# A change to a kernel

A Trainium2 kernel in raw Bass. Each change is traced through the code before it is run; then its result is given, and at the end why.

## The inputs

From the reference program:

~~~python
D_MODEL = 1024
BATCH = 1
SEQ = 1024
DEPTH = 1
DEC_BATCH = 8
DEC_SEQ = 8
PAST_LEN = 2048
PAGE_SIZE = 128
N_HEADS = 8
HEAD_DIM = 64
ATT_WIDTH = N_HEADS * HEAD_DIM
IDX_HEADS = 8
IDX_DIM = 64
TOPK_MAX = 256
Q_BLOCK = 128
HG_HEADS = 4
HG_DK = 128
HG_DV = 128
HG_QK_WIDTH = HG_HEADS * HG_DK
HG_WIDTH = HG_HEADS * HG_DV
HG_CHUNK = 64
PLE_DIM = 256
RMS_EPS = 1e-6
IN_SPLITS = (ATT_WIDTH, ATT_WIDTH, ATT_WIDTH, ATT_WIDTH, IDX_HEADS * IDX_DIM, IDX_DIM, IDX_HEADS, HG_QK_WIDTH, HG_QK_WIDTH, HG_WIDTH, HG_WIDTH, D_MODEL, D_MODEL)
N_IN = sum(IN_SPLITS)
kernel_name = "hybrid_dsa_hgrn2_gated_merge_step"
_drawn_inputs = setup_inputs
def setup_inputs(seed: int = 0) -> dict:
    key = jax.random.key(seed)
    ks = jax.random.split(key, 24)
    n_pages = PAST_LEN // PAGE_SIZE
    n_used = DEC_BATCH * n_pages
    n_phys = n_used + n_used // 4
    def nrm(k, shape, scale):
        return jax.random.normal(k, shape, jnp.float32) * scale
    perm = jax.random.permutation(ks[0], n_phys)
    page_table = perm[:n_used].reshape(DEC_BATCH, n_pages).astype(jnp.int32)
    lb_noise = nrm(ks[1], (DEPTH + 1, HG_QK_WIDTH), 0.3)
    hgrn_lb_logits = lb_noise.at[DEPTH].add(1.0)
    return {
        "x_prompt": nrm(ks[2], (BATCH, SEQ, D_MODEL), 1.0),
        "x_sample": nrm(ks[3], (DEC_BATCH, DEC_SEQ, D_MODEL), 1.0),
        "p_prompt": nrm(ks[4], (DEPTH, BATCH, SEQ, PLE_DIM), 1.0),
        "p_sample": nrm(ks[5], (DEPTH, DEC_BATCH, DEC_SEQ, PLE_DIM), 1.0),
        "cache_k": nrm(ks[6], (DEPTH, n_phys, PAGE_SIZE, N_HEADS, HEAD_DIM), 1.0),
        "cache_v": nrm(ks[7], (DEPTH, n_phys, PAGE_SIZE, N_HEADS, HEAD_DIM), 1.0),
        "cache_kidx": nrm(ks[8], (DEPTH, n_phys, PAGE_SIZE, IDX_DIM), 1.0),
        "state_hgrn": nrm(ks[9], (DEPTH, DEC_BATCH, HG_HEADS, HG_DK, HG_DV), 0.5),
        "page_table": page_table,
        "g_pre": 1.0 + nrm(ks[10], (DEPTH, D_MODEL), 0.05),
        "g_post": 1.0 + nrm(ks[11], (DEPTH, D_MODEL), 0.05),
        "w_in": nrm(ks[12], (DEPTH, D_MODEL, N_IN), D_MODEL ** -0.5),
        "hgrn_lb_logits": hgrn_lb_logits,
        "hgrn_norm_g": 1.0 + nrm(ks[13], (DEPTH, HG_DV), 0.05),
        "w_branch_a": nrm(ks[14], (DEPTH, ATT_WIDTH, D_MODEL), ATT_WIDTH ** -0.5),
        "w_branch_b": nrm(ks[15], (DEPTH, HG_WIDTH, D_MODEL), HG_WIDTH ** -0.5),
        "w_out": nrm(ks[16], (DEPTH, D_MODEL, D_MODEL), D_MODEL ** -0.5),
        "w_ple_gate": nrm(ks[17], (DEPTH, D_MODEL, D_MODEL), D_MODEL ** -0.5),
        "w_ple_proj": nrm(ks[18], (DEPTH, PLE_DIM, D_MODEL), PLE_DIM ** -0.5),
    }
def setup_inputs(seed=0):
    import zlib
    import numpy as np
    out = dict(_drawn_inputs(seed))
    spreads = {}
    factors = {}
    for name, (base, spread) in spreads.items():
        noise = np.random.default_rng([zlib.crc32(name.encode()), seed]).standard_normal(out[name].shape)
        drawn = base * np.exp(spread * noise) if base else spread * noise
        out[name] = jnp.asarray(drawn.astype(out[name].dtype))
    for name, factor in factors.items():
        out[name] = (out[name] * factor).astype(out[name].dtype)
    return out
~~~

## The kernel

This version passes the check below. Parts that the changes do not touch are left out, as marked.

~~~python
import concourse.bass as bass
from concourse import mybir
from contextlib import ExitStack
fp32 = mybir.dt.float32
bf16 = mybir.dt.bfloat16
f32r = mybir.dt.float32r
i32 = mybir.dt.int32
u8 = mybir.dt.uint8
ALU = mybir.AluOpType
ACT = mybir.ActivationFunctionType
AX = mybir.AxisListType
P = 128
D = 1024
KD = D // P
SEQ, BS, TS = 1024, 8, 8
NS = BS * TS
NT = SEQ + NS
QT = SEQ // P
TILES = QT + 1
H, HD = 8, 64
AW = H * HD
HP = AW // P
TOPK = 256
FIRST_SEL = TOPK // P
HH = 4
PAST, PAGE = 2048, 128
NPG = PAST // PAGE
SK = PAST + NS
# ... lines 29 to 32 left out
WC = 256
NW = 2
TC = 384
LEVELS = 7
# ... lines 37 to 41 left out
def hybrid_layer(nc, x_p, x_s, p_p, p_s, ck, cv, cki, st, pt, g_pre, g_post, w_in, lbl, hg_g, w_a, w_b, w_o,
                 w_pg, w_pp, y_p, y_s, k_p, v_p, ki_p, s_p, k_s, v_s, ki_s, s_s):
    with ExitStack() as ctx:
        WORDS = 53210
        base = -(-nc.sbuf_base // 64) * 64
        places = []
        def place_at(a, words):
            assert a + words <= WORDS, a + words
            pad = a % 8
            places.append(nc.alloc_sbuf_tensor_at(f"buf{len(places)}", [P, pad + words], fp32,
                                                  offset=base + 4 * (a - pad)))
# ... lines 53 to 55 left out
        def take(words):
            a = top[0]
            top[0] += words
            return place_at(a, words)
        ident = take(128)
        ones = take(128)
        LEVELM = top[0]
# ... lines 63 to 69 stand in the diff
        epst = take(1)
        hgg = take(1)
        lbl_t = take(8).rearrange("p (r h) -> p r h", r=2)
        lb = take(HH)
        omlb = take(HH)
        pt_sb = take(NPG * BS).bitcast(i32)
        ss = take(TILES)
        rs = take(TILES * 2)
        stat = take(5)
        neg_half = take(1)
        lm_f = take(P)
        def rounded(name, start, k, n):
            t = nc.alloc_sbuf_tensor_at(name, [P, k * n], f32r, offset=base + 4 * start)
            return t[:, :].rearrange("p (k n) -> p k n", k=k)
        take(-top[0] % 16)
        HN = top[0]
        take(KD * NT)
        hn_lo = rounded("hn_lo", HN, KD, NT)
        Y = top[0]
        hn_hi = rounded("hn_hi", Y, KD, NT)
        take(KD * NT)
# ... lines 91 to 93 left out
        take(4 * KD * WC)
        W0 = top[0]
        wbuf = [take(KD * WC).rearrange("p (k n) -> p k n", k=KD) for _ in range(NW)]
# ... lines 97 to 105 left out
        NXB = 6
# ... lines 107 to 116 left out
        mb_s = xm(SK // 2).bitcast(bf16)
# ... lines 118 to 140 left out
        NJ = QT - FIRST_SEL + 1
# ... lines 142 to 146 left out
        qz_at = ZS + n_isc + 2 * SK + 7 * NJ + 7
# ... lines 148 to 152 left out
        qiS = xq(HP * NS).rearrange("p (k t) -> p k t", k=HP)
        pgi = [xq(4 * 64).rearrange("p (g d) -> p g d", g=4) for _ in range(NPI)]
        xq = at(ZS + n_isc + SK + 7 * NJ)
        both = xq(2 * SK)
        junk, cums = both[:, 0:SK], both[:, SK:2 * SK]
        more = xq(SK // 2).bitcast(bf16)
        qT = at(Z)(HP * NT).rearrange("p (k t) -> p k t", k=HP)
        attT = qT
        assert HP * NT <= 5 * NT
        xq = at(ZS)
        KT = xq(HP * NT).rearrange("p (k t) -> p k t", k=HP)
        VN = xq(TILES * AW).rearrange("p (i n) -> p i n", i=TILES)
        KN = VN
        NPP, PTC = 3, 2
        xf = at(Y)
        Pp = [xf(SEQ) for _ in range(NPP)]
        PTp = [xf(SEQ).rearrange("p (j t) -> p j t", t=P) for _ in range(2)]
        KTb = [xf(HP * 512).rearrange("p (k t) -> p k t", k=HP) for _ in range(2)]
        PTs = [xf(512).rearrange("p (j t) -> p j t", j=4) for _ in range(PTC)]
        Psm = xf(SK)
        outm = xf(P)
        mx, nm, rsum, rinv = [xf(4) for _ in range(4)]
        smx, srs, (snm, sri) = xf(8), xf(2), [xf(1) for _ in range(2)]
        n_near = (Z - Y - 3 * SEQ - 2 * SEQ - 2 * HP * 512 - PTC * 512 - SK - P - 28) // AW
        near = [xf(AW) for _ in range(n_near)]
        NPB = NPG + 1
# ... lines 179 to 185 stand in the diff
        C = HH * P
        def four(a):
            return a.rearrange("p (h t) -> p h t", h=HH)
        dec, hv = KT, VN
        xg = at(HN)
        hq = xg(HH * NT).rearrange("p (k t) -> p k t", k=HH)
# ... lines 192 to 196 left out
        KdN = [four(xd(C)) for _ in range(2)]
        S = [four(xd(C)) for _ in range(2)]
# ... lines 199 to 202 left out
        G = [dec] + [None] * LEVELS
        for l in list(range(3, LEVELS + 1)) + [1, 2]:
# ... lines 205 to 207 left out
        S0 = [four(xh(C)) for _ in range(2)]
        hvm = [xh(C) for _ in range(2)]
        S1 = [four(xh(C)) for _ in range(2)]
        xs_ = at(HN)
        sg = [xs_(NT) for _ in range(2)]
        gt = [xs_(NT) for _ in range(2)]
        att_lo, att_hi = rounded("att_lo", Z, HP, NT), rounded("att_hi", Y + HH * NT, HP, NT)
        o_lo, o_hi = rounded("o_lo", Y, HH, NT), rounded("o_hi", HN + 4 * NT, HH, NT)
        NGL = 3
        xn = at(ZS + HP * NT + TILES * AW)
        gl = [xn(NT) for _ in range(NGL)]
# ... lines 219 to 223 left out
        UN = [xo(D) for _ in range(4)] + [xo2(D) for _ in range(4)] + [xp(D)]
# ... lines 225 to 230 left out
        NPT = 4
# ... lines 232 to 257 left out
        t_slots("qi", w_in, KD, O_QI, AW)
        segment("idx")
        t_slots("hv", w_in, KD, O_HV, AW)
        t_slots("ma", w_in, KD, O_MA, 3 * D // 4)
        NOVER = len(slots) - mark
        t_slots("ga", w_in, KD, O_GA, AW)
        t_slots("hg", w_in, KD, O_HG, AW)
        t_slots("hq", w_in, KD, O_HQ, AW)
        t_slots("hf", w_in, KD, O_HF, AW)
# ... lines 267 to 269 left out
        t_slots("q", w_in, KD, O_Q, AW)
        n_slots("k", w_in, O_K, AW)
        segment("qk")
        n_slots("v", w_in, O_V, AW)
        segment("v")
        SPLIT = len(units)
        for kind, mat in (("ya", w_a), ("yb", w_b)):
            for c in range(0, D, WC):
                t_slots(kind, mat, HP, c, WC, c // P)
        segment("merge")
        UO = len(units)
        for mat in (w_o, w_pg):
            for c in range(0, D, WC):
                units.append((mat, KD, c, WC))
        FREED_BY_ACT = {"ki", "q", "k", "v", "hq", "hf", "hv", "ga", "hg", "ma", "mb"}
        slab, n_slabs = {}, 0
# ... lines 286 to 291 stand in the diff
            kind = slots[n][0]
            kept_rows += [(n, "hk"), (n, "f")] if kind == "hf" else [(n, kind)]
        NK = len(kept_rows)
        SILU = ("ga", "hg", "hq")
        unit_end = {s_[2]: n for n, s_ in enumerate(slots)}
        NMS = 2 * KD
        tail_steps = [("norm", 0), ("mix", 0), ("norm", 1), ("mix", 1), ("norm", 2), ("mix", 2), ("norm", 3), ("mix", 3),
# ... lines 299 to 304 left out
        back = [slab["ga"] + k for k in range(HP)]
        gate_no = {}
        for kind, x in tail_steps:
# ... lines 308 to 479 left out
        HUGE = 3.0e38
# ... lines 481 to 508 left out
        def sem(name):
            if name not in made:
                made[name] = ctx.enter_context(nc.semaphore(name))
            return made[name]
# ... lines 513 to 522 left out
        def ring_kept(e):
            return sem(f"ring2_kept_{keeper(e)}"), kept_no[e]
        def serial(eng):
            count = {}
            def run(ins, s_, wait=True):
                count[s_.name] = count.get(s_.name, 0) + 1
                ins.then_inc(s_, 1)
                if wait:
                    eng.wait_ge(s_, count[s_.name])
# ... lines 532 to 541 stand in the diff
                c = x // 4
# ... lines 543 to 550 stand in the diff
                    run(copy(PTs[x % PTC], o), done)
                else:
                    run(copy(PTs[x % PTC][0:NS, 0, :], o[0:NS, 0, :]), done)
            elif kind == "T":
                nj = min(4, att_steps[a][0] + 1 - 4 * x)
                run(copy(PTp[a % 2][:, 4 * x:4 * x + nj, :], o.rearrange("p (j t) -> p j t", t=P)[:, 0:nj, :]), done)
            elif kind == "A":
                i, k = att_pairs[a]
                run(copy(attT[:, k, P * i:P * i + P], o[:, 0:P]), done)
            else:
                run(copy(attT[:, :, SEQ + TS * a:SEQ + TS * a + TS],
                         o[:, 0:HP * TS].rearrange("p (k q) -> p k q", k=HP)), done)
        def page_load(eng, dst, cache, b, g, s_):
            r = eng.value_load(pt_sb[0:1, b * NPG + g:b * NPG + g + 1], min_val=0, max_val=cache.shape[1] - 1)
            eng.dma_start(dst, cache[0][bass.ds(r, 1), :, :, :].rearrange("a p h d -> p (a h d)")).then_inc(s_, 16)
        def idx_load(eng, x, own, name):
# ... lines 567 to 569 left out
            if x >= NPI:
                eng.wait_ge(sem("ring_full"), idx_ring["T", x - NPI] + 1)
            for g in own[x % 2]:
                col = b * NPG + 4 * c + g
                r = eng.value_load(pt_sb[0:1, col:col + 1], min_val=0, max_val=cki.shape[1] - 1)
                eng.dma_start(pgi[x % NPI][:, g, :], cki[0][bass.ds(r, 1), :, :].rearrange("a p d -> p (a d)"))\
# ... lines 576 to 585 left out
        def _(sp):
# ... lines 587 to 591 left out
            def x_load(i):
                if i >= NXB:
                    sp.wait_ge(sem("x_turned"), i - NXB + 1)
                sp.dma_start(xt[i % NXB][0:rows_of(i), :], x_rows(i)).then_inc(sem(f"row_load{i % NXB}"), 16)
            x_load(0)
            sp.dma_start(gpre, g_pre[0:1, :].broadcast_to([P, D])).then_inc(sem("g_rows_load"), 16)
# ... lines 598 to 654 left out
            for b in range(NGB):
                sp.wait_ge(sem(f"gate_stored{b}"), 16 * len(range(b, NK, NGB)))
            for x in range(2):
                page_load(sp, kpage[x], ck, 0, x, sem(f"kpage_load{x}"))
            for n in (seg["qk"][1] - 1, seg["qk"][1] - 2):
                sp.wait_ge(*freed(n))
# ... lines 661 to 667 stand in the diff
                        continue
                    if n >= NKP:
                        sp.wait_ge(sem("ring2_full"), ring_no["K", (n - NKP) // NPG, (n - NKP) % NPG] + 1)
                    page_load(sp, kpage[n % NKP], ck, b, x, sem(f"kpage_load{n % NKP}"))
                    if n == NKP - 1:
                        for n_ in (seg["v"][1] - 1, seg["v"][1] - 2):
# ... lines 674 to 676 left out
                if (kind, x) == ("S", 0) and b >= BS - HH:
# ... lines 678 to 680 left out
            sp.wait_ge(sem("ring2_full"), ring_no["S", BS - 1, n_pch - 1] + 1)
# ... lines 682 to 684 left out
            sp.wait_ge(sem("ring2_full"), len(ring_no))
# ... lines 686 to 690 left out
            def gates_to(m):
                nonlocal ngl
                for g in range(ngl, min(m, len(back))):
                    if g >= NGL:
                        u = g - NGL + 1
                        sp.wait_ge(*((sem("att_gated"), u) if u <= HP else (sem("gate_used"), u - HP)))
# ... lines 697 to 719 left out
            sp.wait_ge(sem("merged"), NMS)
            def p_load(i):
                src = p_p[0, 0, P * i:P * i + P, :] if i < QT else p_s[0].rearrange("b t d -> (b t) d")
                sp.dma_start(ptile[i % NPT][0:rows_of(i), :], src).then_inc(sem(f"row_load{i % NPT}"), 16)
            for i in range(NPT):
                p_load(i)
            sp.dma_start(gpost, g_post[0:1, :].broadcast_to([P, D])).then_inc(sem("g_rows_load"), 16)
            units_to(UO + 3)
            for i in range(NPT, TILES):
                sp.wait_ge(sem("p_turned"), i - NPT + 1)
# ... lines 730 to 750 left out
        def _(pool):
            run = serial(pool)
            s_ = sem("consts")
            run(nc.gpsimd.memset(ident, 0.0), s_)
            run(nc.gpsimd.affine_select(out=ident, in_=ident, compare_op=ALU.not_equal, fill=1.0, base=0,
                                        pattern=[[-1, P]], channel_multiplier=1), s_)
            run(nc.gpsimd.memset(epst, EPS), sem("first_consts"))
            ns = 0
            def split_to(m):
                nonlocal ns
                for u in range(ns, min(m, len(units))):
# ... lines 762 to 766 left out
                    run(nc.gpsimd.tensor_copy(hi, raw), s_)
                    step = 2 if w == WC else kc
                    for k in range(0, kc, step):
                        ks = slice(k, k + step)
                        run(nc.gpsimd.tensor_tensor(lo[:, ks], raw[:, ks], hi[:, ks].bitcast(fp32), ALU.subtract),
                            s_ if k + step < kc else sem("w_split"))
                ns = max(ns, m)
            split_to(2)
            run(nc.gpsimd.memset(ones, 1.0), s_)
            run(nc.gpsimd.memset(neg_half, -0.5), s_)
            def mask(view, tests):
                run(nc.gpsimd.memset(view, 1.0), s_)
                for base, cm, pattern in tests:
                    run(nc.gpsimd.affine_select(out=view, in_=view, compare_op=ALU.is_ge, fill=0.0, base=base,
                                                pattern=pattern, channel_multiplier=cm), s_)
            run(nc.gpsimd.memset(q_eq, 0.0), s_)
            for d in range(-7, 8):
                run(nc.gpsimd.affine_select(out=q_eq, in_=q_eq, compare_op=ALU.not_equal, fill=1.0, base=8 * d,
                                            pattern=[[-1, NS]], channel_multiplier=1), s_)
            for k in range(HP):
                mask(head_of[32 * k:32 * k + 32].rearrange("p (h d) -> p h d", h=2),
                     [(0, 1, [[-TS, 2], [0, HD]]), (TS - 1, -1, [[TS, 2], [0, HD]])])
            run(nc.gpsimd.memset(row_of, 0.0), s_)
            for h in range(2):
                run(nc.gpsimd.affine_select(out=row_of, in_=row_of, compare_op=ALU.not_equal, fill=1.0,
# ... lines 792 to 802 stand in the diff
            for x in range(NPI):
                idx_load(pool, x, POOL_PAGES, "idx_pages_pool")
            for at_, (kind, x, part) in enumerate(mixed):
                if kind == "T":
                    idx_load(pool, x + NPI, POOL_PAGES, "idx_pages_pool")
                elif kind == "D" and (x[1], part[0]) == (0, 0):
# ... lines 809 to 814 left out
                elif kind == "I":
                    i = idx_steps[x][0]
                    if x + 1 == NI or idx_steps[x + 1][0] != i:
                        pool.wait_ge(sem("idx_summed"), x + 1)
                        v = isc_p[:, ioff[i] + P * i:ioff[i] + P * (i + 1)]
                        run(nc.gpsimd.affine_select(out=v, in_=v, compare_op=ALU.is_ge, fill=FLOOR, base=0,
                                                    pattern=[[-1, P]], channel_multiplier=1), sem("idx_masked"))
            pool.wait_ge(sem("idx_sample_kept"), 5)
            v = isc_s[0:NS, PAST:SK]
            run(nc.gpsimd.affine_select(out=v, in_=v, compare_op=ALU.is_ge, fill=FLOOR, base=0,
                                        pattern=[[-1, NS]], channel_multiplier=1), sem("idx_masked"))
            run(nc.gpsimd.affine_select(out=v.rearrange("p (b q) -> p b q", b=BS),
                                        in_=v.rearrange("p (b q) -> p b q", b=BS), compare_op=ALU.is_ge, fill=FLOOR,
                                        base=TS - 1, pattern=[[TS, BS], [0, TS]], channel_multiplier=-1),
                sem("idx_masked"))
            pool.wait_ge(sem("stored"), 16 * 2)
            for i in range(FIRST_SEL):
                v = mb_p[:, moff[i]:moff[i + 1]]
                run(nc.gpsimd.memset(v, 0.0), s_)
                run(nc.gpsimd.affine_select(out=v, in_=v, compare_op=ALU.is_ge, fill=-BIG, base=P * i,
                                            pattern=[[-1, P * (i + 1)]], channel_multiplier=1),
                    s_ if i < FIRST_SEL - 1 else sem("causal_bias"))
            n_silu = 0
            for g, (n, kind) in enumerate(kept_rows):
# ... lines 839 to 841 left out
                if kind in SILU:
                    pool.wait_ge(*freed(n))
                    run(nc.gpsimd.tensor_tensor(gb[g % NGB], gb[g % NGB], zt[n_silu % 2], ALU.mult), sem("gate_silu"))
                    n_silu += 1
            split_to(SPLIT)
            for l in range(LEVELS):
# ... lines 848 to 853 left out
                run(nc.gpsimd.affine_select(out=right, in_=right, compare_op=ALU.is_ge, fill=0.0, base=0,
                                            pattern=[[-blk, nb], [0, half]], channel_multiplier=1), s_)
                run(nc.gpsimd.affine_select(out=right, in_=right, compare_op=ALU.is_ge, fill=0.0, base=half - 1,
                                            pattern=[[blk, nb], [0, half]], channel_multiplier=-1), s_)
# ... lines 858 to 861 left out
            pool.wait_ge(sem("topk_bias"), NJ)
            pool.wait_ge(sem("ring2_full"), ring_no["K", 0, 7] + 1)
            for n in range(BS * NPG):
                if n >= NVP:
                    pool.wait_ge(sem("vpage_used"), n - NVP + 1)
                page_load(pool, vpage[n % NVP], cv, n // NPG, n % NPG, sem(f"vpage_load{n % NVP // 2}"))
            pool.wait_ge(sem("hg_decay_rows"), 16 * HH)
            for l in range(LEVELS):
                if l >= 1:
                    pool.wait_ge(sem("hg_decay"), l)
                for g in groups_at(l):
                    pool.wait_ge(sem("hg_pairs"), pair_no[l, groups[g][1] - 1] + 1)
                    kl = side(hk, g, l, False)
                    run(nc.gpsimd.tensor_tensor(kl, kl, decay(g, l, True), ALU.mult), sem("hg_keys"))
            for k in range(HP):
                pool.wait_ge(sem(f"gate_load{k % NGL}"), 16 * (k // NGL + 1))
                run(nc.gpsimd.tensor_tensor(attT[:, k, :], attT[:, k, :], gl[k % NGL], ALU.mult), sem("att_gated"))
# ... lines 879 to 905 left out
        def _(pe):
            mm = nc.tensor.matmul
# ... lines 908 to 1002 left out
            def first_turns(r):
# ... lines 1004 to 1013 left out
                else:
                    pe.wait_ge(sem("ring_free"), 3)
                    o = ring()
                    mm(o[0:NS, 0:NS], rep_h[0:H, :], wT[0:H, :], start=True, stop=True).then_inc(sem("ring_full"), 1)
            for kind, x, part in mixed:
# ... lines 1019 to 1051 left out
                elif kind == "W":
# ... lines 1053 to 1056 left out
                    pe.wait_ge(sem("smp_ring_free"), smp_no["S", x] + 1)
# ... lines 1058 to 1079 left out
            def scores_of_two(m):
# ... lines 1081 to 1084 left out
                for c in range(0, nk, 512):
                    w = min(512, nk - c)
                    if c:
                        for e in borrowed[m]:
                            pe.wait_ge(*ring_kept(e))
# ... lines 1090 to 1095 left out
            def ring2(e):
                if e in after_bias:
                    pe.wait_ge(sem("att_max"), after_bias[e])
                if before_in_bank[e]:
                    pe.wait_ge(*ring_kept(before_in_bank[e]))
                return ring_bank(e)
            pe.wait_ge(sem("topk_bias"), NJ)
            for e in plan:
# ... lines 1104 to 1106 left out
                elif kind == "T":
# ... lines 1108 to 1112 left out
                    last.then_inc(sem("ring2_full"), 1)
                elif kind == "A":
                    for t_ in (turns(2 * b), turns(2 * b + 1)):
                        for t__ in t_:
                            pe.wait_ge(*ring_kept(t__))
                    o, (i, k) = ring2(e), att_pairs[b]
                    for j in range(i + 1):
                        for h in range(2):
                            last = mm(o[64 * h:64 * h + 64, 0:P], VN[:, j, HD * (2 * k + h):HD * (2 * k + h) + HD],
                                      PTp[h][:, j, :], start=j == 0, stop=j == i, skip_group_check=True)
                    last.then_inc(sem("ring2_full"), 1)
                elif kind == "K":
                    n = b * NPG + x
                    pe.wait_ge(sem(f"kpage_load{n % NKP}"), 16 * (n // NKP + 1))
                    o = ring2(e).rearrange("p (k t) -> p k t", k=HP)
                    for k in range(HP):
                        last = tr(o[:, k, :], kpage[n % NKP][:, P * k:P * k + P], ident)
                    last.then_inc(sem("ring2_full"), 1)
                elif kind == "S":
                    c, w = chunks_s[x]
                    if x < 4:
                        for g in range(4 * x + 2, 4 * x + 4):
                            pe.wait_ge(*ring_kept(("K", b, g)))
                    if b == 0 and x == 0:
                        pe.wait_ge(sem("queries_spread"), 1)
# ... lines 1138 to 1148 stand in the diff
                    o = ring2(e).rearrange("p (j t) -> p j t", t=P)
                    for j in range(4 * x, min(4 * x + 4, NPB)):
                        w = P if j < NPG else NS
                        last = tr(o[0:w, j - 4 * x, :], Psm[:, P * j:P * j + w], ident)
                    last.then_inc(sem("ring2_full"), 1)
                elif kind == "V":
                    if b >= 1 and x == 0:
                        pe.wait_ge(sem("smp_outm"), b)
                    pe.wait_ge(*ring_kept(("P", b, x)))
                    for j in range(4 * x, min(4 * x + 4, NPB)):
# ... lines 1159 to 1161 left out
                        for k in range(HP):
                            r = P if j < NPG else NS
                            v_ = vpage[n % NVP] if j < NPG else VN[0:NS, QT, :]
                            last = mm(bank(7)[32 * k:32 * k + 32, 0:P], PTs[x % PTC][0:r, j - 4 * x, 32 * k:32 * k + 32],
                                      v_[0:r, P * k:P * k + P], start=j == 0, stop=j == NPG, skip_group_check=True)
                        last.then_inc(sem("vpage_used") if j < NPG else sem("smp_pv"), 1)
                elif kind == "O":
                    pe.wait_ge(sem("smp_outm"), b + 1)
                    mm(ring2(e)[:, 0:HP * TS], outm, row_of, start=True, stop=True).then_inc(sem("ring2_full"), 1)
            for e in latest.values():
                pe.wait_ge(*ring_kept(e))
            pe.wait_ge(sem("hg_rows"), 16 * 2 * HH)
            def pairs(l, i):
# ... lines 1175 to 1179 left out
                for h in range(HH):
                    last = mm(o[0:r, h, 0:r], hk[:, h, t], hq[:, h, t], start=True, stop=True)
# ... lines 1182 to 1232 left out
            def sample_state(b):
                pe.wait_ge(sem(f"state_load{b % 2}"), 16 * (b // 2 + 1))
                o = four(bank(0))
                for h in range(HH):
                    last = mm(o[:, h, TS * b:TS * b + TS], S0[b % 2][:, h, :],
                              hq[:, h, SEQ + TS * b:SEQ + TS * b + TS], start=False, stop=b == BS - 1,
                              skip_group_check=True)
# ... lines 1240 to 1274 left out
            pe.wait_ge(sem("att_split"), HP)
# ... lines 1276 to 1288 left out
            def done(last, n, u, s_):
                if n % TILES == TILES - 1:
                    last.then_inc(sem("unit_used"), 1)
                else:
                    last.then_inc(s_, 1)
            def high(k):
                return mix_hi[k // 4][:, k % 4, :]
            def product(o, x, wt, i, ks, w, t0=0, first=True, final=True):
                terms = [(x[0], wt[0]), (x[0], wt[1]), (x[1], wt[0])]
                steps = [(k, x_, w_) for k in ks for x_, w_ in terms]
                for m, (k, x_, w_) in enumerate(steps):
                    last = mm(o, x_(k)[:, P * i:P * i + rows_of(i)], w_[:, k, t0:t0 + w], start=first and m == 0,
# ... lines 1301 to 1304 left out
            def out_u(c, i, ks):
# ... lines 1306 to 1308 left out
                    if n >= 4:
                        pe.wait_ge(sem("u_kept"), n - 3)
                o = bank(4 + n % 4)[0:rows_of(i), 0:WC]
                final = ks[-1] == KD - 1
                last = product(o, mix_x, (w_hi[u % 2], w_lo[u % 2]), i, ks, WC, first=ks[0] == 0, final=final)
                if final:
                    done(last, n, u, sem("u_full"))
            def turn_p_rows(i):
                r = rows_of(i)
                pe.wait_ge(sem(f"row_load{i % NPT}"), 16 * (len(range(i % NPT, TILES, NXB)) + i // NPT + 1))
                if i >= 2:
                    pe.wait_ge(sem("p_split"), i - 1)
                o = bank(i % 2).rearrange("p (k t) -> p k t", k=4)
                for k in range(2):
                    last = tr(o[:, k, 0:r], ptile[i % NPT][0:r, P * k:P * k + P], ident[0:r, 0:r])
                last.then_inc(sem("p_turned"), 1)
            def turn_h(i):
                r = rows_of(i)
                pe.wait_ge(sem("h_ready"), i + 1)
# ... lines 1328 to 1333 left out
            def out_gate(c, i):
# ... lines 1335 to 1342 left out
                done(product(o[:, WC:2 * WC], emb_x, (wpp_hi, wpp_lo), i, range(2), WC, WC * c), n, u,
# ... lines 1344 to 1349 left out
            pe.wait_ge(sem("merged"), NMS)
# ... lines 1351 to 1372 left out
        def _(act):
# ... lines 1374 to 1382 left out
            def row_root(i):
                r = rows_of(i)
                act.wait_ge(sem(f"row_load{i % NXB}"), 16 * (i // NXB + 1))
                run(A(sq_junk[0:r, :], xt[i % NXB][0:r, :], ACT.Square, accum_out=ss[0:r, i:i + 1]), ch)
                run(A(rs[0:r, i:i + 1], ss[0:r, i:i + 1], ACT.Sqrt, scale=1.0 / D, bias=epst[0:r, :]), sem("x_root"))
# ... lines 1388 to 1442 left out
            for kind, x, part in mixed:
# ... lines 1444 to 1463 left out
                elif kind == "I":
# ... lines 1465 to 1469 left out
                    run(A(rel[x % NREL][:, 0:w], o[:, 0:w], ACT.Relu, scale=HD ** -0.5), sem("ring_free"))
# ... lines 1471 to 1488 left out
            for g, (n, kind) in enumerate(kept_rows):
# ... lines 1490 to 1499 left out
                elif kind == "hk":
                    run(A(d0, p0, ACT.Sigmoid, scale=-1.0), ch)
                    run(A(d1, p1, ACT.Sigmoid, scale=-1.0), ch)
                    run(A(gb[g % NGB], gb[g % NGB], ACT.Copy, scale=omlb[:, h:h + 1]), sem("hk_ready"))
# ... lines 1504 to 1521 left out
            for n in range(*seg["qk"]):
                if slots[n][0] == "k":
                    act.wait_ge(sem("topk_bias"), NJ)
# ... lines 1525 to 1534 left out
            for e in plan:
                kind, b, x = e
                if kind == "E":
# ... lines 1538 to 1540 left out
                    run(A(p_, p_, ACT.Exp, bias=nm[:, b % 4:b % 4 + 1], scale=-1.0,
                          accum_out=rsum[:, b % 4:b % 4 + 1]), sem("att_exp"))
                elif kind == "X":
                    act.wait_ge(sem("smp_max"), b + 1)
                    p_ = Psm[:, 0:SK // 2] if x == 0 else Psm[:, SK // 2:SK]
                    run(A(p_, p_, ACT.Exp, bias=snm, scale=-1.0, accum_out=srs[:, x:x + 1]), sem("smp_exp"))
# ... lines 1547 to 1573 left out
            def rescale(h):
# ... lines 1575 to 1579 left out
                run(A(d1, p1, ACT.Ln, scale=1.0 / P, bias=epst), sem("hn_mean"))
                run(A(gt[h % 2], gt[h % 2], ACT.Exp, scale=-0.5), sem("hn_rescale"))
# ... lines 1582 to 1592 left out
                act.wait_ge(sem("merged"), KD + blk + 1)
# ... lines 1594 to 1631 left out
        def _(dve):
# ... lines 1633 to 1641 left out
            def norm_rows(i):
# ... lines 1643 to 1645 left out
                run(V.scalar_tensor_tensor(out=x_, in0=x_, scalar=rs[0:r, TILES + i:TILES + i + 1], in1=gpre[0:r, :],
                                           op0=ALU.mult, op1=ALU.mult), sem("x_normed"))
# ... lines 1648 to 1675 left out
            run(V.tensor_scalar(omlb, lb, -1.0, 1.0, ALU.mult, ALU.add), sem("omlb_ready"))
            dve.wait_ge(sem("consts_done"), 1)
            dve.wait_ge(sem("ring_free"), 2)
            run(V.tensor_scalar(wis[:, 0:QT, :], kiN[:, 0:QT, 64:KIW], H ** -0.5, None, ALU.mult), sem("wis_ready"))
            run(V.tensor_scalar(wis[0:NS, QT, :], kiN[0:NS, QT, 64:KIW], H ** -0.5, None, ALU.mult), sem("wis_ready"))
# ... lines 1681 to 1707 left out
            for kind, x, part in mixed:
                if kind == "B":
                    spread()
                elif kind == "I":
# ... lines 1712 to 1716 left out
                    if h == 0:
                        run(V.tensor_scalar(dst, src, wis[:, i, 0:1], None, ALU.mult), sem("idx_summed"))
                    else:
                        run(V.scalar_tensor_tensor(out=dst, in0=src, scalar=wis[:, i, h:h + 1], in1=dst, op0=ALU.mult,
                                                   op1=ALU.add), sem("idx_summed"))
# ... lines 1722 to 1736 left out
            def count(op, thr):
                for j, v in enumerate(views):
                    r = v.shape[0]
                    t = 0.0 if thr is None else thr.bitcast(fp32)[0:r, j:j + 1]
                    run(V.tensor_scalar(marks[j][0:r], v, t, None, op, ALU.add, accum_out=CN[0:r, j:j + 1]), ch,
                        wait=j == NJ - 1)
# ... lines 1743 to 1756 left out
            def bias(j):
# ... lines 1758 to 1768 left out
                run(V.tensor_scalar(dst, eq, -1.0, BIG, ALU.add, ALU.mult), sem("topk_bias"))
            dve.wait_ge(sem("idx_masked"), NJ + 1)
# ... lines 1771 to 1777 left out
            for h in range(H):
                p0 = 64 * (h % 2)
                src = qT[p0:p0 + 64, h // 2, SEQ:NT].rearrange("p (b q) -> p b q", b=BS)
                run(V.tensor_copy(Qz[p0:p0 + 64, h // 2, :, h % 2, :], src), ch if h < H - 1 else sem("queries_spread"))
            dve.wait_ge(sem("causal_bias"), 1)
            dve.wait_ge(sem("unit_used"), SPLIT)
            for e in plan:
                kind, b, x = e
                if kind == "R":
# ... lines 1787 to 1789 left out
                    if b >= NPP:
                        dve.wait_ge(sem("ring2_full"), ring_no[turns(b - NPP)[-1]] + 1)
                    run(V.tensor_tensor_reduce(out=p_[:, 0:nk], in0=bank(2 * (b % 2), 2)[:, 0:nk],
                                               in1=mb_p[:, moff[i]:moff[i + 1]], scale=-1.0, scalar=HUGE,
                                               op0=ALU.add, op1=ALU.min, accum_out=nm[:, b % 4:b % 4 + 1]), sem("att_max"))
                elif kind == "N":
# ... lines 1796 to 1799 left out
                    run(V.tensor_scalar(p_, p_, rinv[:, q:q + 1], None, ALU.mult), sem("att_normed"))
                elif (kind, x) == ("X", 0):
                    run(V.tensor_reduce(snm, smx[:, 0:5], AX.X, ALU.min), sem("smp_max"))
                elif kind == "M":
# ... lines 1804 to 1807 left out
                    run(V.scalar_tensor_tensor(out=outm, in0=bank(7)[:, 0:P], scalar=sri, in1=head_of, op0=ALU.mult,
                                               op1=ALU.mult), sem("smp_outm"))
                elif e in ring_no and keeper(e) == "dve":
                    ring_copy(dve, run, V.tensor_copy, e)
            dve.wait_ge(sem("ring2_full"), len(ring_no))
            run(V.memset(S[0], 0.0), sem("hg_state_zero"))
            def decays(l):
                n = G[l + 1].shape[2]
                two = G[l][:, :, 0:2 * n].rearrange("p h (n two) -> p h n two", two=2)
                run(V.tensor_tensor(G[l + 1], two[:, :, :, 0], two[:, :, :, 1], ALU.mult), sem("hg_decay"))
            def scale(l, g):
                if l == 0:
                    t = slice(*tokens(g))
                    run(V.tensor_tensor(hq[:, :, t], hq[:, :, t], dec[:, :, t], ALU.mult), sem("hg_q"))
                else:
                    q = side(hq, g, l - 1, True)
                    run(V.tensor_tensor(q, q, decay(g, l - 1, False), ALU.mult), sem("hg_q"))
            def collect(l, i):
# ... lines 1826 to 1830 left out
                if l < 0:
                    run(V.tensor_tensor(a_, o, ident[0:r, 0:r].unsqueeze(1).broadcast_to([r, HH, r]), ALU.mult),
# ... lines 1833 to 1836 left out
                        for v in (a_, levelm[0:r, l, :, 0:r], o)]
                run(V.copy_predicated(*cols), sem("hg_pairs_kept"))
            for l in [-1] + list(range(LEVELS)):
                for g in groups_at(l):
                    for i in range(*groups[g]):
                        collect(l, i)
# ... lines 1843 to 1850 stand in the diff
                    dve.wait_ge(sem("hg_supdate"), b - 1)
                run(V.tensor_scalar(hvm[b % 2][0:NS, :], hv[0:NS, QT, :], b_of[0:NS, b:b + 1], None, ALU.mult),
                    sem("hg_values"))
            values(0)
            values(1)
            for i in range(QT):
# ... lines 1857 to 1860 left out
                for h in range(HH):
                    run(V.scalar_tensor_tensor(out=S[(i + 1) % 2][:, h, :], in0=S[i % 2][:, h, :],
                                               scalar=G[LEVELS][:, h, i:i + 1], in1=u_[:, h, :], op0=ALU.mult,
                                               op1=ALU.add), ch if h < HH - 1 else sem("hg_state"))
# ... lines 1865 to 1869 left out
                for h in range(HH):
                    run(V.scalar_tensor_tensor(out=S1[b % 2][:, h, :], in0=S0[b % 2][:, h, :],
                                               scalar=G[3][:, h, SEQ // TS + b:SEQ // TS + b + 1], in1=u_[:, h, :],
                                               op0=ALU.mult, op1=ALU.add), ch if h < HH - 1 else sem("hg_sstate"))
                if b + 2 < BS:
                    values(b + 2)
            def norm(h):
                dve.wait_ge(sem("hn_rescale"), h + 1)
                run(V.scalar_tensor_tensor(out=oT[:, h, :], in0=oT[:, h, :], scalar=hgg, in1=gt[h % 2], op0=ALU.mult,
                                           op1=ALU.mult), ch)
                g = gate_no["norm", h]
                dve.wait_ge(sem(f"gate_load{g % NGL}"), 16 * (g // NGL + 1))
                run(V.tensor_tensor(oT[:, h, :], oT[:, h, :], gl[g % NGL], ALU.mult), sem("gated"))
                run(V.memset(stat[0:1, 1:2], 0.0), sem("gate_used"))
            def mix(m):
# ... lines 1885 to 1889 left out
                for j, (p_, d_) in enumerate(t_parts(n, mixT[:, blk, :] if kind == "ya" else mt)):
                    run(V.tensor_tensor(d_, p_, g_parts[j][1], ALU.mult), free_sem["dve", n % 2] if j else ch)
# ... lines 1892 to 1894 left out
                run(V.memset(stat[0:1, 1:2], 0.0), sem("merged"))
# ... lines 1896 to 1922 left out
            for i in range(TILES):
                r = rows_of(i)
                dve.wait_ge(sem("u_squares"), i + 1)
                run(V.tensor_reduce(gsum[0:r, i:i + 1], gss[0:r, 4 * i:4 * i + 4], AX.X, ALU.add), sem("out_mean"))
# ... lines 1927 to 1933 left out
                run(V.tensor_tensor(h, h, xr[i % 2][0:r, :], ALU.add), sem("h_ready"))
            h_low(TILES - 3)
            for c in range(4):
                for i in range(TILES):
                    n, r = TILES * c + i, rows_of(i)
                    dve.wait_ge(sem("out_sig"), n + 1)
                    s_, y = sgo[n % 2][0:r, :], UN[i][0:r, WC * c:WC * c + WC]
                    run(V.tensor_tensor(s_, bank(4 + n % 4)[0:r, WC:2 * WC], s_, ALU.mult), ch)
                    run(V.tensor_tensor(y, y, s_, ALU.add), sem("out_y"))
# ... lines 1943 to 1965 left out
~~~

## The check

Each version is built for the chip and then run in the instruction-level simulator with its race detector on. The run must end, and the outputs must be finite and agree with the reference within bounds. A version can fail by a data race, a semaphore race, a deadlock, NaN or inf, wrong values, a read of memory that it has not written, or a refusal by the build. The simulator fills memory that was never written with NaN and refuses most reads of bytes that still belong to an earlier tile.

## Change 1, to the kernel above

~~~diff
--- before.py
+++ after.py
@@ -63,7 +63,6 @@
         levelm = take(1024).bitcast(u8).rearrange("p (l h t) -> p l h t", l=8, h=HH)
         head_of = take(P)
         row_of = take(HP * TS)
-        sel_b = take(BS * P // 2).bitcast(bf16).rearrange("p (b k h q) -> p b k h q", b=BS, k=HP, h=4)
         q_eq = take(64)
         rep_h = take(64)
         b_of = take(8)
@@ -179,7 +178,9 @@
         xk, xv = at(Z + HP * NT), at(ZS + HP * NT + TILES * AW)
         NKP = 8
         kpage = [xk(AW) for _ in range(2)] + near[:NKP - 2]
-        vpage = near[NKP - 2:] + [xv(AW) for _ in range(4)]
+        vpage = near[NKP - 2:] + [xv(AW) for _ in range(2)]
+        bias_s = [v.bitcast(bf16) for v in [xv(AW // 2) for _ in range(4)]]
+        bias_new = xf(BS * NS // 2).bitcast(bf16).rearrange("p (b w) -> p b w", b=BS)
         NVP = len(vpage)
         assert 4 * NKP <= 4 * NPG and NVP >= 8 and NVP % 2 == 0
         Qz = at(WORDS - HP * BS * 32)(HP * BS * 32).rearrange("p (k b h q) -> p k b h q", k=HP, b=BS, h=4)
@@ -286,6 +287,7 @@
         for kind, n in (("ga", HP), ("hg", HP), ("ma", KD), ("mb", KD), ("hq", HH), ("hk", HH), ("f", HH), ("hv", HH)):
             slab[kind] = n_slabs
             n_slabs += n
+        bias_d = nc.dram_tensor("bias_scratch", (NS, SK), bf16, kind="Internal").ap()
         gates_d = nc.dram_tensor("gates_scratch", (n_slabs, P, NT), fp32, kind="Internal").ap()
         kept_rows = []
         for n in range(*seg["gates"]):
@@ -532,10 +534,15 @@
             return run
         def raw_free(u):
             return sem("w_split"), u + 1
+        def rows_loaded(j):
+            return len(range(j, TILES, NXB))
+        def bias_rows(b, c, w):
+            return bias_d[TS * b:TS * b + TS, c:c + w].unsqueeze(0).broadcast_to([P // TS, TS, w])
         def ring_bank(e):
             return bank(ring_bank_no[e])
         def ring_copy(eng, run, copy, e):
             kind, a, x = e
+            b = a
             o, done = ring_bank(e), ring_kept(e)[0]
             eng.wait_ge(sem("ring2_full"), ring_no[e] + 1)
             if kind == "K":
@@ -543,8 +550,11 @@
                 run(copy(KTb[c % 2][:, :, P * (x % 4):P * (x % 4) + P], o.rearrange("p (k t) -> p k t", k=HP)), done)
             elif kind == "S":
                 c, w = chunks_s[x]
-                run(nc.vector.tensor_scalar(Psm[:, c:c + w], o[:, 0:w], -1.0, HUGE, ALU.mult, ALU.min,
-                                            accum_out=smx[:, x:x + 1]), done)
+                j = x if x < 4 else 4
+                eng.wait_ge(sem(f"row_load{j}"), 16 * (rows_loaded(j) + (b + 1 if x < 4 else BS)))
+                sb = bias_s[j][:, 0:w] if x < 4 else bias_new[:, b, :]
+                run(nc.vector.tensor_tensor_reduce(out=Psm[:, c:c + w], in0=o[:, 0:w], in1=sb, scale=-1.0, scalar=HUGE,
+                                                   op0=ALU.add, op1=ALU.min, accum_out=smx[:, x:x + 1]), done)
             elif kind == "P":
                 o = o.rearrange("p (j t) -> p j t", t=P)
                 if x < n_pch - 1:
@@ -661,7 +671,19 @@
             store(k_p[0, 0].rearrange("(i p) h d -> p i (h d)", p=P), KN[:, 0:QT, :])
             store(k_s[0].rearrange("b t h d -> (b t) (h d)"), KN[0:NS, QT, :])
             sp.wait_ge(sem("unit_used"), SPLIT)
+            sp.wait_ge(sem("topk_bias"), NJ)
+            sp.dma_start(bias_d, mb_s[0:NS, :]).then_inc(sem("row_load5"), 16)
+            sp.wait_ge(sem("row_load5"), 16 * (rows_loaded(5) + 1))
+            for b in range(BS):
+                sp.dma_start(bias_new[:, b, :], bias_rows(b, PAST, NS))\
+                  .then_inc(sem("row_load4"), 16)
             for kind, b, x in smp_plan:
+                if kind == "K" and x % 4 == 0:
+                    j = x // 4
+                    if b:
+                        sp.wait_ge(*ring_kept(("S", b - 1, j)))
+                    sp.dma_start(bias_s[j], bias_rows(b, 512 * j, 512))\
+                      .then_inc(sem(f"row_load{j}"), 16)
                 if kind == "K":
                     n = b * NPG + x
                     if n < 2:
@@ -792,11 +814,6 @@
                                             base=-TS * h, pattern=[[-32, HP], [-1, TS]], channel_multiplier=1), s_)
             mask(b_of[0:NS], [(0, 1, [[-8, BS]]), (7, -1, [[8, BS]])])
             mask(rep_h[0:H], [(0, -8, [[1, NS]]), (7, 8, [[-1, NS]])])
-            run(nc.gpsimd.memset(sel_b[0:NS], 0.0), s_)
-            for h in range(2):
-                run(nc.gpsimd.affine_select(out=sel_b[0:NS, :, :, h, :], in_=sel_b[0:NS, :, :, h, :],
-                                            compare_op=ALU.not_equal, fill=1.0, base=0,
-                                            pattern=[[-TS, BS], [0, HP], [-1, TS]], channel_multiplier=1), s_)
             run(nc.gpsimd.memset(stat[0:1, 4:5], 0.0), sem("consts_done"))
             split_to(seg_unit["gates"] + 1)
             pool.wait_ge(sem("small_load"), 16 * 4)
@@ -1138,11 +1155,9 @@
                     o = ring2(e)
                     for k in range(HP):
                         keys = KTb[x % 2][:, k, :] if x < 4 else KT[:, k, SEQ:NT]
-                        mm(o[32 * k:32 * k + 32, 0:w], Qz[:, k, b, :, :].rearrange("p h q -> p (h q)"), keys,
-                           start=True, stop=False, skip_group_check=True)
-                    mm(o[:, 0:w], sel_b[0:NS, b, :, :, :].rearrange("p k h q -> p (k h q)"),
-                       mb_s[0:NS, c:c + w], start=False, stop=True, skip_group_check=True)\
-                        .then_inc(sem("ring2_full"), 1)
+                        last = mm(o[32 * k:32 * k + 32, 0:w], Qz[:, k, b, :, :].rearrange("p h q -> p (h q)"), keys,
+                                  start=True, stop=True, skip_group_check=True)
+                    last.then_inc(sem("ring2_full"), 1)
                 elif kind == "P":
                     if x in (0, 2):
                         pe.wait_ge(sem("smp_exp"), 2 * b + 1 + x // 2)
@@ -1843,8 +1858,8 @@
                     if l < 0 and g == 0:
                         dve.wait_ge(sem("hg_decay_rows"), 16 * HH)
                     scale(l + 1, g)
-                if 0 <= l + 1 < LEVELS:
-                    decays(l + 1)
+                    if l >= 0 and g == 1:
+                        decays(l)
             dve.wait_ge(sem("hv_kept"), TILES)
             def values(b):
                 if b >= 2:
~~~

### Trace

1. The hunks in order.
   - `sel_b` leaves the constants (8·128/2 = 512 words).
   - `vpage` loses two of its four `xv` pages. `bias_s` takes four 256-word tiles there, and `bias_new` takes 256 words after `near`.
   - `bias_scratch` is a new DRAM tensor, (64, 2112) bf16.
   - `rows_loaded` and `bias_rows` are added. The "S" copy becomes a `tensor_tensor_reduce` with new waits on `row_load0..4`.
   - SP stores `mb_s` on `row_load5`, loads `bias_new` on `row_load4`, and reloads `bias_s[j]` on `row_load{j}`.
   - Pool loses the `sel_b` fill.
   - PE loses the `sel_b` matmul.
   - DVE's `decays` moves from after iteration l to group 1 of iteration l+1.

2. Space. The `xv` tiles were 4·512 = 2048 words and are now 2·512 + 4·256 = 2048, so they end at the same relative place. The removed 512 words is a multiple of 16, so the padding before `HN` is unchanged and every later base moves down by 512. `Qz` hangs from `WORDS` and moves away from its neighbours. `bias_new` needs 256 words between the last `near` page and Z. The fixed tiles take 3072+2048+4096+1024+2112+128+28 = 12508 words, which is 220 modulo 512. The printed takes between Y and the wbuf end are multiples of 512, which leaves a remainder of 292, and 256 fits. Z's own line is left out. The NVP assertion keeps its parity, and its lower bound depends on that same unprinted Z.

3. Who fills the bias? DVE's `bias` writes `mb_s` and counts `topk_bias`. SP waits `topk_bias` >= NJ, stores to DRAM, and waits `row_load5` >= 16*(rows_loaded(5)+1). rows_loaded(5) = len(range(5,9,6)) = 1, so the wait is for 32: 16 from x tile 5 and 16 from the store. The Trainium skill's DMA page says that only the full increment means the data landed, and this wait asks for it. The DRAM readback is ordered.

4. Is the row selection right? PSUM partition p = 32k+8h+q holds query q. `bias_rows` repeats rows 8b..8b+7 sixteen times, so partition p gets row 8b + p%8. That is what `sel_b` selected. For the arithmetic, the "R" step uses the same op form, scale -1.0 with add and min, and `Psm` again holds -(score+bias). Operands are one PSUM fp32 and one SBUF bf16, and only one tensor input comes from PSUM, which is legal.

5. Are the S waits exact? rows_loaded is 2,2,2,1,1,1 for j = 0..5. S(0,0) waits 16*(2+1) = 48. S(3,1) waits 16*(2+4) = 96. S(7,3) waits 16*(1+8) = 144. Before reloading `bias_s[j]` for b, SP waits for `ring_kept(("S", b-1, j))`, so one load per semaphore is in flight. `row_load4` has eight loads in flight, but every reader asks for the full 16*(1+8) = 144. Both close.

6. Can SP's new wait form a cycle? At K(b,4j) it needs S(b-1,j), whose pages are from sequence b-1 and were issued earlier. For b = 0 there is no wait, and the load is issued ahead of the `n < 2` skip. The part of `smp_plan` that could reorder this is left out. No printed cycle exists.

7. PE's S group is now one matmul per 32-partition quadrant, start=True and stop=True. The zero region is bank × quadrant, so the four do not clear one another. `last` carries the increment, and matmuls complete in program order.

8. Does moving `decays` starve anyone? Iteration l of DVE runs `scale(l+1)`, which uses `decay(g, l)` from G[l], built in iteration l-1. At l = 0 it is `dec`, and at l = 6 it is G[6] from iteration 5. Pool level l waits `hg_decay` >= l, reached at iteration l-1, group 1. That iteration's pairs need only keys of level l-2. Total count stays 7 provided group 1 exists at each level; `groups_at` is left out. No fault is shown.

9. Who else reads the borrowed semaphores? Besides the x tiles, the final phase uses `row_load{i % NPT}` with NPT = 4 for `p_load`. PE's `turn_p_rows` waits `16 * (len(range(i % NPT, TILES, NXB)) + i // NPT + 1)`. No hunk alters that line.

10. By hand, for i = 0 the wait is 16*(2+0+1) = 48: two x loads and one p load. After the change, `row_load0` already stands at 16*(2+8) = 160 once S(7,0) has been kept, before any p load. For i = 3 the wait is 16*(1+0+1) = 32, against 16*(1+8) = 144. For i = 4 it is 16*(2+1+1) = 64 against 160 or more. For i = 8 it is 16*(2+2+1) = 80 against 160. All nine waits are met by bias loads alone.

11. Does another line order PE behind the p loads? Both SP and PE pass `merged` >= NMS and then run independently. SP issues `p_load(0)` to `p_load(3)`, and the DMA page puts roughly 2 µs on each completion. PE's transposes read `ptile[i % NPT][0:r, ...]` after this wait. The other printed wait there, `p_split` >= i-1, concerns the bank and earlier reads, not the load. For i >= 4, SP waits `p_turned`, which orders the overwrite after the read of i-4 but not the new read after the new load. The `ptile` DMA write and the PE read are therefore unordered.

12. Is this a semaphore race instead? The bias increments and that of the first p load on each of `row_load0` to `row_load3` arrive in a fixed order through the kept and merged chains, and the threshold is simply stale. The unordered pair is a write and a read of `ptile` bytes. Wrong values or unwritten bytes would follow from the same pair, but the race detector meets the pair itself. The bias path, the matmul group and the moved decays show no earlier fault. The forecast is a data race on `ptile`, at the first `turn_p_rows`.

Verdict before the run: it fails with a data race (chance of passing: 6 in 100).

### Result

The version failed with a data race.

~~~text
RaceCondition: Single-core race (core 0)
READ(buf159_236) without proper synchronization with prior op WRITE(buf159_236) that updates row_load0 to 176, but this READ only waited on row_load0 >= 160. The prior op is SDMA packets on HWDGE queue of SP (qSPDynamicHW) engines 0,1,2,3,4,5,6,7,8,9,10,11,12,13,14,15 (#405 on engine 0).
Prior Instruction I-3665 :  SP DMACopy wait:S[merged]>=16 out=[dt.float32@buf159_236_set:[[256, 128], [1, 256]]] in=[dt.float32@in_p_prompt_dram_set:[[256, 128], [1, 256]]] queue=qSPDynamicHW mode=Copy oob_is_err=True cce_op=AluOpType.bypass single_packet=False ant_dge_precooked=True  update:S[row_load0]+=16
Current Instruction I-17006 :  PE Matmult wait:S[row_load0]>=48 out=[dt.float32@PS_set:[[4096, 128], [1, 128]]] in=[dt.float32@buf0_49_set:[[128, 128], [1, 128]], dt.float32@buf159_236_set:[[256, 128], [1, 128]]] start_tensor_calc=True stop_tensor_calc=True is_transpose=True tile_size=(128, 128) tile_position=(0, 0) 
~~~

## Trying a fix

Steps 9 to 11 found it: PE Matmult I-17006 carries `S[row_load0]>=48`, while SP DMACopy I-3665 raises `row_load0` to 176; 160 is what the read is credited with. `turn_p_rows` must also count the BS bias loads on each of `row_load0` to `row_load3`.

~~~diff
--- before.py
+++ after.py
@@ -1331,5 +1331,5 @@
             def turn_p_rows(i):
                 r = rows_of(i)
-                pe.wait_ge(sem(f"row_load{i % NPT}"), 16 * (len(range(i % NPT, TILES, NXB)) + i // NPT + 1))
+                pe.wait_ge(sem(f"row_load{i % NPT}"), 16 * (rows_loaded(i % NPT) + BS + i // NPT + 1))
                 if i >= 2:
                     pe.wait_ge(sem("p_split"), i - 1)
~~~

With BS counted, `turn_p_rows` waits for 176 at i = 0, 160 at i = 3, 192 at i = 4 and 208 at i = 8, exactly the values its own p loads produce, so it neither passes early nor deadlocks. Space and semaphore totals stay the same. The risk left is a later use of `row_load4` or `row_load5` in left-out lines, likely for `xr`, whose count would be stale too. Chance of passing: 72 in 100.

The patched version passed the check.

The pass confirms that the counts in `turn_p_rows` now include each tile's own p load, and that no other use of `row_load4` or `row_load5` fails this check; the try's worry about `xr` was a guess at left-out lines. The patch cures the fault, adds no order beyond the load each read needs and keeps the whole change. No other printed wait needs mending. The patched version was not run on a chip.

## Why change 1 failed

The rule is that a wait for at least a count on the semaphore that a DMA raises orders a read after that DMA only if the count cannot be reached without that DMA's own full increment. It comes from the code's counts and the Trainium skill's DMA page, which takes a DMA's data as landed only after all 16. Before the change only x loads came first, so the old threshold included the p load. A chip would be harmed too: PE could read stale bytes of `ptile`.

The trace in hindsight. The forecast was right, and by the true cause. Steps 9 to 11 decided it: the unaltered wait in `turn_p_rows`, and no other order between SP's load and PE's read. One sentence of step 4 is false: the removed fill zeroed `sel_b` and then set ones in it only `for h in range(2)`, so partitions 32k+16 to 32k+31 used to get no bias and now get the row 8b + p%8 too. This does no harm, since the mask `head_of` is zero on those partitions and `outm` is multiplied by it. Step 2 rested on the left-out line that sets Z, step 6 on left-out lines around `smp_plan`, and step 8 on the left-out `groups_at` and `decay`. The patched version keeps all three parts of the change, so its pass settles them for this check, though no run tested one of them alone.

To carry over. When a change adds DMA increments to a semaphore that already exists, recompute every later wait on that semaphore, on all engines and under every modulus that builds its name, and check that each threshold still includes its own load.
